# A change to a kernel

A Trainium2 kernel in Tile for eight cores. Each change is traced through the code before it is run; then its result is given, and at the end why.

## The inputs

From the reference program:

~~~python
D_MODEL = 2048
BATCH = 1
SEQ = 256
DEPTH = 1
GRID_W = 64
NA_HEADS = 16
NA_HEAD_DIM = 64
NA_WIDTH = NA_HEADS * NA_HEAD_DIM
WIN_ROWS = 8
WIN_COLS = 16
F_GROUPS = 4
F_GROUP_DIM = 256
F_WIDTH = F_GROUPS * F_GROUP_DIM
MIX_IN_WIDTH = 3 * NA_WIDTH + F_WIDTH
N_BRANCHES = 2
N_GROUPS = 4
EXPERTS_PER_GROUP = 8
N_EXPERTS = N_GROUPS * EXPERTS_PER_GROUP
TOP_K = 2
D_EXPERT = 512
EXPERT_BLOCK = 128
N_MOD = 6
EPS = 1e-6
NEG_INF = -1e30
kernel_name = 'hybrid_na_fnet_hmoe_encoder'
_drawn_inputs = setup_float32
def setup_float32(seed: int = 0) -> dict:
    key = jax.random.key(0)
    ks = jax.random.split(key, 24)
    L, D = DEPTH, D_MODEL
    return {
        'x': _normal(ks[0], (BATCH, SEQ, D), 1.0),
        'c': _normal(ks[1], (BATCH, D), 1.0),
        'norm1_g': 1.0 + _normal(ks[2], (L, D), 0.02),
        'norm2_g': 1.0 + _normal(ks[3], (L, D), 0.02),
        'ada_w': _normal(ks[4], (L, D, N_MOD * D), 0.5 * D ** -0.5),
        'ada_b': _normal(ks[5], (L, N_MOD * D), 0.02),
        'mix_in_w': _normal(ks[6], (L, D, MIX_IN_WIDTH), D ** -0.5),
        'na_rpb': _normal(ks[7], (L, NA_HEADS, 2 * WIN_ROWS - 1, 2 * WIN_COLS - 1), 0.1),
        'na_out_w': _normal(ks[8], (L, NA_WIDTH, D), NA_WIDTH ** -0.5),
        'fourier_out_w': _normal(ks[9], (L, F_WIDTH, D), F_WIDTH ** -0.5),
        'branch_gate_w': _normal(ks[10], (L, D, N_BRANCHES * D), D ** -0.5),
        'branch_gate_b': _normal(ks[11], (L, N_BRANCHES * D), 0.02),
        'mix_out_w': _normal(ks[12], (L, D, D), D ** -0.5),
        'router_group_w': _normal(ks[13], (L, D, N_GROUPS), D ** -0.5),
        'router_group_b': _normal(ks[14], (L, N_GROUPS), 0.01),
        'router_expert_w': _normal(ks[15], (L, D, N_EXPERTS), D ** -0.5),
        'router_expert_b': _normal(ks[16], (L, N_EXPERTS), 0.01),
        'expert_w_gate': _normal(ks[17], (L, N_EXPERTS, D, D_EXPERT), D ** -0.5),
        'expert_w_up': _normal(ks[18], (L, N_EXPERTS, D, D_EXPERT), D ** -0.5),
        'expert_w_down': _normal(ks[19], (L, N_EXPERTS, D_EXPERT, D), D_EXPERT ** -0.5),
        'final_g': 1.0 + _normal(ks[20], (D,), 0.02),
    }
def setup_float32(seed=0):
    import zlib
    import numpy as np
    out = dict(_drawn_inputs(seed))
    spreads = {}
    factors = {'norm1_g': 8.0,
     'norm2_g': 6.378,
     'ada_b': 3.294,
     'na_rpb': 8.0,
     'branch_gate_b': 8.0,
     'router_group_b': 8.0,
     'router_expert_b': 8.0,
     'final_g': 2.879}
    for name, (base, spread) in spreads.items():
        noise = np.random.default_rng([zlib.crc32(name.encode()), seed]).standard_normal(out[name].shape)
        drawn = base * np.exp(spread * noise) if base else spread * noise
        out[name] = jnp.asarray(drawn.astype(out[name].dtype))
    for name, factor in factors.items():
        out[name] = (out[name] * factor).astype(out[name].dtype)
    return out
def setup_inputs():
    return {k: jnp.asarray(v).astype(jnp.bfloat16) for k, v in setup_float32(0).items()}
~~~

## The kernel

This version passes the check below.

~~~python
import ml_dtypes
import numpy as np
import concourse.bass as bass
from concourse.libnrt import PhysicalAddress
from concourse.replica_groups import get_dma_mask_from_physical, logical_to_physical_core_id
from concourse import mybir
C = ("core_a", "core_b", "hbm")
GROUPS = [list(range(8))]
BF, F16, F32 = mybir.dt.bfloat16, mybir.dt.float16, mybir.dt.float32
ACT = mybir.ActivationFunctionType
ALU = mybir.AluOpType
AX = mybir.AxisListType
ET = mybir.EngineType
EPS = 1e-6
D = 2048
CAP = 64
KB = 1024
def input_shard_spec():
    return {
        "na_rpb": (None, C, None, None),
        "na_out_w": (None, None, C),
        "fourier_out_w": (None, None, C),
        "mix_out_w": (None, None, C),
        "router_group_w": (None, C, None),
        "router_expert_w": (None, C, None),
        "expert_w_gate": (None, C, None, None),
        "expert_w_up": (None, C, None, None),
        "expert_w_down": (None, C, None, None),
    }
def _tables():
    p = np.arange(128)
    t16 = np.stack([p, 127 - p, p % 64], 1)
    t16 = np.concatenate([np.broadcast_to(p, (128, 128)), t16], 1).astype(np.float32)
    q = np.arange(256)
    col = q % 64
    cs = np.clip(col - 8, 0, 48)
    ok = (col[None, :] >= cs[:, None]) & (col[None, :] < cs[:, None] + 16)
    mask = np.where(ok, 0.0, -1e30).astype(np.float32)
    mrev = mask[0:128, 0:64][::-1].astype(ml_dtypes.bfloat16)
    th = 2 * np.pi * ((np.outer(q, q) % 256) / 256.0)
    cf, sf = np.cos(th) / 16, np.sin(th) / 16
    def kp(a):
        return a.reshape(2, 128, -1).transpose(1, 0, 2).reshape(128, -1)
    f16 = np.concatenate([kp(cf), kp(-sf)], 1).astype(np.float16)
    return t16, mrev, f16
def kernel(tc, ins, outs):
    nc = tc.nc
    out = outs[0]
    pid = nc.partition_id()
    t16_np, mrev_np, f16_np = _tables()
    t16_d = nc.inline_tensor(t16_np)
    mrev_d = nc.inline_tensor(mrev_np)
    f16_d = nc.inline_tensor(f16_np)
    SYNC = mybir.DependencyInfo(mybir.DependencyClass.Sync, mybir.DependencyReason.DATA)
    with (
        tc.sbuf_pool(name="big", bufs=1) as big,
        tc.sbuf_pool(name="ms", bufs=1) as ms,
        tc.tile_pool(name="dr", bufs=1, space=bass.MemoryType.DRAM) as drp,
        tc.psum_pool(name="pp", bufs=6) as pp,
        tc.psum_pool(name="pq", bufs=1) as pqp,
        tc.manual_schedule(),
    ):
        def bt(name, shape, dt, off):
            return big.tile(shape, dt, name=name, offset=off * KB)
        def mt(name, shape, dt):
            return ms.tile(shape, dt, name=name)
        npb = [0]
        def ps(shape, dt=F32):
            npb[0] += 1
            return pp.tile(shape, dt, name=f"ps{npb[0]}", tag="b")
        I32 = mybir.dt.int32
        nr = [0]
        def rsqrt(ss, n):
            nr[0] += 1
            vh = mt(f"rv{nr[0]}", [128, n], F32)
            y = mt(f"ry{nr[0]}", [128, n], F32)
            t = mt(f"rt{nr[0]}", [128, n], F32)
            nc.vector.tensor_scalar(vh[:], ss, 1.0 / D, EPS, ALU.mult, ALU.add)
            nc.vector.tensor_scalar(y[:].bitcast(I32), vh[:].bitcast(I32), 1, None, ALU.logical_shift_right)
            nc.vector.tensor_scalar(y[:].bitcast(I32), y[:].bitcast(I32), -1.0, float(0x5F1FFFF9), ALU.mult, ALU.add)
            for c0, c1 in ((-0.703952253, 2.38924456 * 0.703952253), (-0.5, 1.5)):
                nc.vector.tensor_tensor(t[:], y[:], y[:], ALU.mult)
                nc.vector.scalar_tensor_tensor(t[:], t[:], c0, vh[:], ALU.mult, ALU.mult)
                nc.vector.scalar_tensor_tensor(y[:], t[:], c1, y[:], ALU.add, ALU.mult)
            return y
        epc = mt("epc", [128, 1], F32)
        nc.vector.memset(epc[:], EPS)
        dum = mt("dum", [128, 1], F32)
        nc.scalar.activation(dum[:], epc[:], ACT.Sqrt)
        def rsqrt_act(ss, n):
            nr[0] += 1
            y = mt(f"ry{nr[0]}", [128, n], F32)
            nc.scalar.activation(y[:], ss, ACT.Sqrt, scale=1.0 / D, bias=epc[:])
            nc.vector.reciprocal(y[:], y[:])
            return y
        hist = []
        side = pid % 2
        other = (pid + 1) % 2
        def wdma(o, i, depth=4, swap=False):
            n = o.shape[1] // 2
            for j, sl in enumerate((slice(0, n), slice(n, 2 * n))):
                src = i[:, bass.ds((other if j else side) * n, n)] if swap else i[:, sl]
                ins_ = nc.sync.dma_start(out=o[:, sl], in_=src)
                if len(hist) >= depth:
                    tc.add_manual_dep(ins_.ins, hist[-depth].ins.name, SYNC, reason="pace")
                hist.append(ins_)
        def kp(ap):
            return ap.rearrange("(k p) f -> p k f", p=128)
        def allgather(dst, src, pat):
            with tc.collective(replica_groups=GROUPS, shared_outs=[dst], sems=1) as cc:
                inc = cc.remote_dma_broadcast_einops(dst, src, remote_sem=cc.sems[0], repeat=pat)
                cc.wait_inc(cc.sems[0], inc, acquire=[dst])
        pm = mt("pm", [128, 4], F32)
        modall = mt("modall", [128, 8, 4], F32)
        va = mt("va", [128, 128], BF)
        vb = mt("vb", [48, 128], BF)
        t16 = mt("t16", [128, 131], F32)
        nc.scalar.dma_start(out=t16[:], in_=t16_d[:, :])
        nc.scalar.dma_start(out=vb[0:16, :], in_=ins["c"][0].rearrange("(a b) -> a b", b=128))
        nc.scalar.dma_start(out=vb[16:32, :], in_=ins["norm1_g"][0].rearrange("(a b) -> a b", b=128))
        nc.scalar.dma_start(out=vb[32:48, :], in_=ins["norm2_g"][0].rearrange("(a b) -> a b", b=128))
        nc.scalar.dma_start(out=va[0:96, :], in_=ins["ada_b"][0].rearrange("(a b) -> a b", b=128))
        z = bt("z", [2, 16, 64], BF, 142)
        nc.vector.memset(z[:], 0.0)
        nc.scalar.dma_start(out=z[:, 0:15, 16:47], in_=ins["na_rpb"][0])
        mrev = bt("mrev", [128, 1, 64], BF, 140)
        pd = drp.tile([2, 1024], BF, name="pd")
        bm = bt("bm", [128, 2, 384], BF, 154)
        nc.scalar.dma_start(out=va[96:128, :], in_=ins["branch_gate_b"][0].rearrange("(a b) -> a b", b=128))
        iota = t16[:, 0:64]
        ioc = t16[:, 130:131]
        onf = mt("onf", [128, 128], F32)
        nc.vector.memset(onf[:], 1.0)
        x = bt("x", [128, 2, D], BF, 0)
        for t in range(2):
            wdma(x[:, t, :], ins["x"][0, t * 128:t * 128 + 128, :])
        ada = ins["ada_w"][0]
        def load256(name, src, off, swap=False):
            w = bt(name, [128, 16, 256], BF, off)
            src = kp(src)
            for hf in range(2):
                wdma(w[:, hf * 8:hf * 8 + 8, :], src[:, bass.ds((other if hf else side) * 8, 8) if swap else slice(hf * 8, hf * 8 + 8), :])
            return w
        def load_ada(name, piece, off):
            return load256(name, ada[:, bass.ds(pid * 256 + piece * D, 256)], off)
        w_sc1 = load_ada("w_sc1", 1, 8)
        nc.sync.dma_start(out=pd[:], in_=z[:].rearrange("a b c -> a (b c)"))
        w_sh1 = load_ada("w_sh1", 0, 16)
        mi = ins["mix_in_w"][0]
        wqkvu = [bt(f"w{n}", [128, 8, 256], BF, 48 + 4 * i) for i, n in enumerate("qkvu")]
        for i, w in enumerate(wqkvu):
            wdma(w[:], kp(mi[bass.ds(side * 1024, 1024), bass.ds((pid // 2) * 256 + i * 1024, 256)]))
        wq, wk, wv, wu = wqkvu
        for h in range(2):
            st = 7 * 64 + 31 - 255
            win = pd[h:h + 1, st:st + 384]
            nc.sync.dma_start(out=bm[:, h, :], in_=bass.AP(tensor=win.tensor, offset=win.offset, ap=[[1, 128], [1, 384]]))
        nc.sync.dma_start(out=mrev[:, 0, :], in_=mrev_d[:, :])
        cfs = bt("cfs", [128, 2, 2, 256], F16, 152)
        nc.sync.dma_start(out=cfs[:].rearrange("p a b c -> p (a b c)"), in_=f16_d[:, :])
        fh = bt("fh", [128, 2, 256], F16, 164)
        bg = [load256(f"bg{b}", ins["branch_gate_w"][0][:, bass.ds(pid * 256 + b * D, 256)], 108 + 8 * b, True) for b in range(2)]
        wno = [bt("wnao", [128, 8, 256], BF, 124), bt("wfo", [128, 8, 256], BF, 128)]
        wdma(wno[0][:], kp(ins["na_out_w"][0]))
        wdma(wno[1][:], kp(ins["fourier_out_w"][0]))
        gb = mt("gb", [1, 2, 256], BF)
        for i, piece in enumerate((2, 5)):
            nc.sync.dma_start(out=gb[:, i, :], in_=ins["ada_b"][0:1, bass.ds(pid * 256 + piece * D, 256)])
        w_g1 = load_ada("w_g1", 2, 84)
        wout = load256("wout", ins["mix_out_w"][0], 132)
        xs = mt("xs", [128, 2, 256], BF)
        wr = mt("wr", [128, 2, 36], BF)
        nc.sync.dma_start(out=wr[:, :, 0:4], in_=kp(ins["router_group_w"][0]))
        nc.sync.dma_start(out=wr[:, :, 4:36], in_=kp(ins["router_expert_w"][0]))
        rb = mt("rb", [128, 36], BF)
        nc.sync.dma_start(out=rb[:, 0:4], in_=ins["router_group_b"][0].partition_broadcast(128))
        nc.sync.dma_start(out=rb[:, 4:36], in_=ins["router_expert_b"][0].partition_broadcast(128))
        w_sc2 = load_ada("w_sc2", 4, 68)
        w_sh2 = load_ada("w_sh2", 3, 76)
        fgb = mt("fgb", [128, 256], BF)
        nc.sync.dma_start(out=fgb[:], in_=ins["final_g"][bass.ds(pid * 256, 256)].partition_broadcast(128))
        idf = mt("idf", [128, 128], F32)
        idb = mt("idb", [128, 128], BF)
        tab = mt("tab", [128, 512], F16)
        id16, rev16, tri16, one16 = (tab[:, 128 * i:128 * i + 128] for i in range(4))
        nc.vector.tensor_scalar(idb[:], t16[:, 0:128], t16[:, 128:129], None, ALU.is_equal)
        nc.vector.tensor_scalar(idf[:], t16[:, 0:128], t16[:, 128:129], None, ALU.is_equal)
        nc.vector.tensor_scalar(id16, t16[:, 0:128], t16[:, 128:129], None, ALU.is_equal)
        nc.gpsimd.tensor_scalar(rev16, t16[:, 0:128], t16[:, 129:130], None, ALU.is_equal)
        nc.gpsimd.tensor_scalar(tri16, t16[:, 0:128], t16[:, 128:129], None, ALU.is_gt)
        nc.gpsimd.memset(one16, 1.0)
        pvb = ps([128, 48], BF)
        nc.tensor.transpose(pvb[:], vb[:], idb[0:48, 0:48])
        pva = ps([128, 128], BF)
        nc.tensor.transpose(pva[:], va[:], idb[:])
        vbt = mt("vbt", [128, 3, 16], F32)
        nc.vector.tensor_copy(vbt[:].rearrange("p a b -> p (a b)"), pvb[:])
        vat = mt("vat", [128, 8, 16], F32)
        nc.vector.tensor_copy(vat[:].rearrange("p a b -> p (a b)"), pva[:])
        xr = bt("xr", [128, 16, 256], F32, 24)
        ss = mt("ss", [128, 2], F32)
        for t in range(2):
            nc.scalar.activation(xr[:, 8 * t:8 * t + 8, :].rearrange("p a b -> p (a b)"), x[:, t, :], ACT.Square, accum_out=ss[:, t:t + 1])
        xT = []
        for g in range(4):
            pt = ps([128, 4, 256], BF)
            for t in range(2):
                for a in range(4):
                    k = 4 * g + a
                    nc.tensor.transpose(pt[:, a, t * 128:t * 128 + 128], x[:, t, k * 128:k * 128 + 128], idb[:])
            xT.append(pt)
        rs = rsqrt_act(ss[:], 2)
        cth = mt("cth", [128, 16], F32)
        nc.scalar.activation(cth[:], vbt[:, 0, :], ACT.Tanh, scale=0.5)
        dg = bt("dg", [128, 2, 128], F32, 165)
        prs = ps([128, 2, 128])
        for t in range(2):
            nc.vector.tensor_scalar(dg[:, t, :], idf[:], rs[:, t:t + 1], None, ALU.mult)
            nc.tensor.matmul(prs[:, t, :], onf[:], dg[:, t, :], start=True, stop=True)
        rsb = bt("rsb", [128, 1, 256], F32, 166)
        nc.vector.tensor_copy(rsb[:, 0, :], prs[:].rearrange("p a b -> p (a b)"))
        cnd = mt("cnd", [128, 16], F32)
        nc.vector.scalar_tensor_tensor(cnd[:], cth[:], 1.0, vbt[:, 0, :], ALU.add, ALU.mult)
        nc.vector.tensor_scalar(cnd[:], cnd[:], 0.5, None, ALU.mult)
        chl = mt("chl", [128, 16, 2], F16)
        nc.vector.tensor_copy(chl[:, :, 0], cnd[:])
        nc.vector.tensor_tensor(chl[:, :, 1], cnd[:], chl[:, :, 0], ALU.subtract)
        own = mt("own", [128, 8, 2], F32)
        nc.vector.tensor_copy(own[:], vat[:, :, bass.ds(pid * 2, 2)])
        nc.vector.tensor_copy(xs[:], x[:, :, bass.ds(pid * 256, 256)])
        own2 = mt("own2", [128, 2, 2], F32)
        nc.vector.tensor_copy(own2[:], vbt[:, 1:3, bass.ds(pid * 2, 2)])
        hb = mt("hb", [128, 4], F32)
        nc.vector.tensor_scalar(hb[:], own[:, 6:8, :].rearrange("p a b -> p (a b)"), 0.5, None, ALU.mult)
        def gemv_cols(wa, wb):
            p = ps([128, 4, 2])
            first = True
            for i, w in enumerate((wa, wb)):
                for k in range(16):
                    for j in range(2):
                        nc.tensor.matmul(p[:, i * 2 + j, :], w[:, k, j * 128:j * 128 + 128], chl[:, k, :],
                                         start=first, stop=(i == 1 and k == 15 and j == 1), skip_group_check=True)
                        first = False
            return p
        def mod_pair(p, dst, piece_sc, piece_sh, gain):
            m4 = mt(f"m4_{piece_sc}", [128, 2, 2], F32)
            nc.vector.tensor_reduce(m4[:].rearrange("p a b -> p (a b)"), p[:], AX.X, ALU.add)
            t2 = mt(f"m2_{piece_sc}", [128, 2], F32)
            nc.vector.tensor_tensor(t2[:], m4[:, 0, :], own[:, piece_sc, :], ALU.add)
            nc.vector.scalar_tensor_tensor(dst[:, 0:2], t2[:], 1.0, gain, ALU.add, ALU.mult)
            nc.vector.tensor_tensor(dst[:, 2:4], m4[:, 1, :], own[:, piece_sh, :], ALU.add)
        pg = gemv_cols(w_sc1, w_sh1)
        def scale_x(g):
            nc.vector.tensor_tensor(xr[:, bass.ds((other if g // 2 else side) * 8 + (g % 2) * 4, 4), :], xT[g][:], rsb[:].broadcast_to([128, 4, 256]), ALU.mult)
        scale_x(0)
        mod_pair(pg, pm, 1, 0, own2[:, 0, :])
        for g in range(1, 4):
            scale_x(g)
        allgather(modall[:], pm[:], "R p f -> S p R f")
        def warm(n, after=None):
            p = ps([128, 512])
            if after is not None:
                nc.tensor.matmul(p[:, 0:2], idf[:], after, start=True, stop=True)
            for i in range(n):
                nc.tensor.matmul(p[:], id16, tab[:], start=True, stop=True)
        warm(14)
        hhi = bt("hhi", [128, 16, 256], F16, 100)
        hlo = bt("hlo", [128, 8, 256], F16, 40)
        modl = mt("modl", [128, 8, 4], F32)
        def make_h(hf):
            nc.vector.tensor_copy(modl[:, 4 * hf:4 * hf + 4, :], modall[:, bass.ds((other if hf else side) * 4, 4), :])
            for g in range(4 * hf, 4 * hf + 4):
                sl = slice(2 * g, 2 * g + 2)
                for a in range(2):
                    k = 2 * g + a
                    nc.vector.tensor_scalar(xr[:, k, :], xr[:, k, :], modl[:, g, a:a + 1], modl[:, g, 2 + a:3 + a], ALU.mult, ALU.add)
                nc.scalar.copy(hhi[:, sl, :], xr[:, sl, :])
        make_h(0)
        for g in range(4):
            sl = slice(2 * g, 2 * g + 2)
            eng = nc.vector if g >= 2 else nc.gpsimd
            eng.tensor_tensor(hlo[:, sl, :], xr[:, sl, :], hhi[:, sl, :], ALU.subtract)
        half = bass.ds((pid % 2) * 128, 128)
        for i in range(2):
            nc.gpsimd.tensor_copy(fh[:, :, i * 128:i * 128 + 128], cfs[:, i, :, half])
        for h in range(2):
            nc.vector.tensor_tensor(bm[:, h].rearrange("p (a c) -> p a c", c=64), bm[:, h].rearrange("p (a c) -> p a c", c=64), mrev[:].broadcast_to([128, 6, 64]), ALU.add)
        rqk = bt("rqk", [128, 2, 256], F32, 172)
        rvu = bt("rvu", [128, 768], F16, 176)
        ag1 = bt("ag1", [128, 8, 2, 256], F16, 140)
        ag1_f = ag1[:].rearrange("p r a b -> p r (a b)")
        block = tc.collective(replica_groups=GROUPS, shared_outs=[rqk[:], rvu[:], ag1_f], sems=3)
        cc = block.__enter__()
        qk = bt("qk", [128, 2, 256], F32, 148)
        pq, pk, pv, pu = (ps([128, 2, 256]) for _ in range(4))
        def proj(p, w, h, first, last):
            for k in range(8):
                for j in range(2):
                    nc.tensor.matmul(p[:, j, :], w[:, k, j * 128:j * 128 + 128], h[:, k, :], start=(first and k == 0 and j == 0),
                                     stop=(last and k == 7 and j == 1), skip_group_check=True)
        for k in range(8):
            for p, w in ((pq, wq), (pk, wk)):
                for j in range(2):
                    nc.tensor.matmul(p[:, j, :], w[:, k, j * 128:j * 128 + 128], hhi[:, k, :], start=(k == 0 and j == 0), stop=False, skip_group_check=True)
        proj(pq, wq, hlo, False, True)
        proj(pk, wk, hlo, False, True)
        sc = [ps([128, 2, 256]) for _ in range(2)]
        for h in range(2):
            for t in range(2):
                nc.tensor.matmul(sc[h][:, t, :], rev16, bm[:, h, 128 - 128 * t:384 - 128 * t], start=(t == 0), stop=False, skip_group_check=True)
        proj(pu, wu, hhi, True, True)
        for k in range(8):
            for t in range(2):
                nc.tensor.matmul(pv[:, t, :], hhi[:, k, t * 128:t * 128 + 128], wv[:, k, :], start=(k == 0 and t == 0), stop=(k == 7 and t == 1), skip_group_check=True)
        sqk = bt("sqk", [128, 2, 256], F32, 170)
        svu = bt("svu", [128, 768], F16, 174)
        theirs, ours = bass.ds(other, 1), bass.ds(side, 1)
        nc.scalar.mul(sqk[:, 0:1, :], pq[:, theirs, :], 0.125)
        nc.vector.tensor_copy(sqk[:, 1:2, :], pk[:, theirs, :])
        nc.scalar.copy(svu[:, 256:768], pu[:].rearrange("p a b -> p (a b)"))
        nc.scalar.copy(svu[:, 0:256].rearrange("p (t f) -> p t f", t=2), pv[:, :, bass.ds(other * 128, 128)])
        if True:
            for arm in tc.SwitchCoreId([ET.Pool]):
                rank = arm.logical % 8
                mate = rank ^ 1
                phys = [logical_to_physical_core_id(arm.logical - rank + r, arm.node_id_4, trn_type="TRN2") for r in (rank, mate)]
                mask = get_dma_mask_from_physical(phys[0], phys[1])
                to = PhysicalAddress.from_phys(phys[1])
                for i, (d, sr_) in enumerate(((rqk, sqk), (rvu, svu))):
                    cc.remote_dma(d[:], sr_[:], remote_sem=cc.sems[i], pid=to.pnc, routing_id=to.rid, dma_engine_mask=mask)
                    cc.wait_inc(cc.sems[i], mask.bit_count(), acquire=[d[:]])
        nc.vector.scalar_tensor_tensor(qk[:, 0:1, :], pq[:, ours, :], 0.125, rqk[:, 0:1, :], ALU.mult, ALU.add)
        nc.vector.tensor_tensor(qk[:, 1:2, :], pk[:, ours, :], rqk[:, 1:2, :], ALU.add)
        p32 = bt("p32", [128, 2, 2, 256], F32, 156)
        p16 = bt("p16", [128, 2, 2, 256], F16, 160)
        pT = bt("pT", [128, 2, 2, 256], F16, 162)
        nmx = mt("nmx", [128, 2, 2], F32)
        zs = mt("zs", [128, 2, 2], F32)
        for t in range(2):
            for h in range(2):
                hs = slice(64 * h, 64 * h + 64)
                nc.tensor.matmul(sc[h][:, t, :], qk[hs, 0, t * 128:t * 128 + 128], qk[hs, 1, :], start=False, stop=True, skip_group_check=True)
        make_h(1)
        for h in range(2):
            nc.vector.tensor_reduce(nmx[:, h, :], sc[h][:], AX.X, ALU.max, negate=True)
            for t in range(2):
                nc.scalar.activation(p32[:, h, t, :], sc[h][:, t, :], ACT.Exp, bias=nmx[:, h, t:t + 1], accum_out=zs[:, h, t:t + 1])
        v = mt("v", [128, 2, 128], F16)
        uT = bt("uT", [128, 2, 256], F16, 150)
        nc.vector.tensor_tensor(uT[:], pu[:], rvu[:, 256:768].rearrange("p (j f) -> p j f", j=2), ALU.add)
        for h in range(2):
            nc.vector.reciprocal(zs[:, h, :], zs[:, h, :])
            for t in range(2):
                nc.vector.tensor_scalar(p16[:, h, t, :], p32[:, h, t, :], zs[:, h, t:t + 1], None, ALU.mult)
        nc.vector.tensor_tensor(v[:], pv[:, :, bass.ds(side * 128, 128)], rvu[:, 0:256].rearrange("p (t f) -> p t f", t=2), ALU.add)
        vs = bt("vs", [128, 2, 256], F16, 151)
        for t in range(2):
            p = ps([128, 256])
            for j in range(2):
                nc.tensor.matmul(p[:], uT[:, j, t * 128:t * 128 + 128], fh[:, j, :], start=(j == 0), stop=(j == 1))
            nc.scalar.copy(vs[:, t, 0:128], p[:, 0:128])
            nc.scalar.mul(vs[:, t, 128:256], p[:, 128:256], -1.0)
        gt = bt("gt", [128, 2, 2, 256], F32, 164)
        def gate(b, j):
            p = ps([128, 256])
            for k in range(16):
                nc.tensor.matmul(p[:], bg[b][:, k, j * 128:j * 128 + 128], hhi[:, k, :], start=(k == 0), stop=(k == 15))
            nc.scalar.activation(gt[:, b, j, :], p[:], ACT.Tanh, scale=0.5, bias=hb[:, b * 2 + j:b * 2 + j + 1])
        gate(0, 0)
        po = ps([128, 256])
        s1 = ms.tile([128, 2, 256], F16, name="s1", tag="s", bufs=2)
        for h in range(2):
            pt = ps([128, 2, 256], F16)
            for kt in range(2):
                for t in range(2):
                    nc.tensor.transpose(pt[:, kt, t * 128:t * 128 + 128], p16[:, h, t, kt * 128:kt * 128 + 128], id16)
            nc.vector.tensor_copy(pT[:, h], pt[:])
        for h in range(2):
            for kt in range(2):
                nc.tensor.matmul(po[64 * h:64 * h + 64, :], v[:, kt, 64 * h:64 * h + 64], pT[:, h, kt, :], start=(kt == 0), stop=(kt == 1))
        nc.vector.tensor_copy(s1[:, 0, :], po[:])
        py = ps([128, 256])
        for i in range(2):
            for t in range(2):
                nc.tensor.matmul(py[:], vs[:, t, i * 128:i * 128 + 128], cfs[:, i, t, :], start=(i == 0 and t == 0), stop=(i == 1 and t == 1))
        nc.scalar.copy(s1[:, 1, :], py[:])
        inc = cc.remote_dma_broadcast_einops(ag1_f, s1[:].rearrange("p a b -> p (a b)"), remote_sem=cc.sems[2], repeat="R p f -> S p R f")
        cc.wait_inc(cc.sems[2], inc, acquire=[ag1_f])
        block.__exit__(None, None, None)
        for b, j in ((1, 0), (0, 1), (1, 1)):
            gate(b, j)
        gbc = mt("gbc", [128, 2, 256], F32)
        gbc = mt("gbc", [128, 2, 256], F32)
        grow = [None, None]
        def gemv_rows(w, i):
            p = ps([2, 256])
            for k in range(16):
                nc.tensor.matmul(p[:], chl[:, k, :], w[:, k, :], start=(k == 0), stop=(k == 15))
            grow[i] = bt(f"grow{i}", [2, 256], F32, 42 if i == 0 else 47)
            nc.vector.tensor_copy(grow[i][:], p[:])
        def gate_bcast(i, f):
            p = ps([128, 256])
            nc.tensor.matmul(p[:], onf[0:2, :], grow[i][:], start=True, stop=False)
            nc.tensor.matmul(p[:], one16[0:1, :], gb[:, i, :], start=False, stop=True)
            nc.scalar.mul(gbc[:, i, :], p[:], f)
        s2 = ms.tile([128, 2, 256], F16, name="s2", tag="s", bufs=2)
        ab = bt("ab", [128, 2, 256], F32, 40)
        for j in range(2):
            p = ps([128, 2, 256])
            for b in range(2):
                for r in range(8):
                    nc.tensor.matmul(p[:, b, :], wno[b][:, r, j * 128:j * 128 + 128], ag1[:, r, b, :], start=(r == 0), stop=(r == 7))
            nc.vector.scalar_tensor_tensor(ab[:], gt[:, :, j, :], 1.0, p[:], ALU.add, ALU.mult)
            nc.vector.tensor_tensor(s2[:, j, :], ab[:, 0, :], ab[:, 1, :], ALU.add)
        ag2 = bt("ag2", [128, 8, 2, 256], F16, 148)
        allgather(ag2[:].rearrange("p r a b -> p r (a b)"), s2[:].rearrange("p a b -> p (a b)"), "R p f -> S p R f")
        gemv_rows(w_g1, 0)
        gate_bcast(0, 0.5)
        rp = mt("rp", [128, 79], F32)
        nc.vector.memset(rp[:, 78:79], 0.0)
        mod_pair(gemv_cols(w_sc2, w_sh2), rp[:, 74:78], 4, 3, own2[:, 1, :])
        x1 = mt("x1", [128, 2, 256], F32)
        px = ps([128, 2, 256])
        for t in range(2):
            for k in range(16):
                r, j = divmod(k, 2)
                nc.tensor.matmul(px[:, t, :], ag2[:, r, j, t * 128:t * 128 + 128], wout[:, k, :], start=(k == 0), stop=(k == 15))
        wrf = mt("wrf", [128, 2, 36], F32)
        nc.vector.tensor_copy(wrf[:], wr[:])
        pc0 = ps([36, 1])
        for j in range(2):
            nc.tensor.matmul(pc0[:], wrf[:, j, :], rp[:, 76 + j:77 + j], start=(j == 0), stop=(j == 1))
        nc.vector.tensor_copy(rp[0:36, 78:79], pc0[:])
        nc.vector.tensor_tensor(x1[:], px[:], gbc[:, 0:1, :].broadcast_to([128, 2, 256]), ALU.mult)
        nc.vector.tensor_tensor(x1[:], x1[:], xs[:], ALU.add)
        s3 = ms.tile([128, 512], F16, name="s3", tag="s", bufs=2)
        nc.vector.tensor_copy(s3[:], x1[:].rearrange("p t f -> p (t f)"))
        junk = bt("junk", [128, 256], F32, 47)
        for t in range(2):
            nc.scalar.activation(junk[:], x1[:, t, :], ACT.Square, accum_out=rp[:, 72 + t:73 + t])
        xaT = bt("xaT", [128, 2, 256], F32, 44)
        pt = ps([128, 2, 256])
        for j in range(2):
            for t in range(2):
                nc.tensor.transpose(pt[:, j, t * 128:t * 128 + 128], x1[:, t, j * 128:j * 128 + 128], idf[:])
            nc.vector.tensor_scalar(xaT[:, j, :], pt[:, j, :], rp[:, 74 + j:75 + j], None, ALU.mult)
        pl = ps([128, 2, 36])
        for t in range(2):
            for j in range(2):
                nc.tensor.matmul(pl[:, t, :], xaT[:, j, t * 128:t * 128 + 128], wrf[:, j, :], start=(j == 0), stop=(j == 1))
        nc.vector.tensor_copy(rp[:, 0:72], pl[:].rearrange("p t f -> p (t f)"))
        agx = bt("agx", [128, 8, 2, 256], F16, 156)
        agr = bt("agr", [128, 8, 79], F32, 164)
        agx_f = agx[:].rearrange("p r a b -> p r (a b)")
        with tc.collective(replica_groups=GROUPS, shared_outs=[agx_f, agr[:]], sems=2) as cc:
            i1 = cc.remote_dma_broadcast_einops(agx_f, s3[:], remote_sem=cc.sems[0], repeat="R p f -> S p R f")
            i2 = cc.remote_dma_broadcast_einops(agr[:], rp[:], remote_sem=cc.sems[1], repeat="R p f -> S p R f")
            cc.wait_inc(cc.sems[1], i2, acquire=[agr[:]])
            cc.wait_inc(cc.sems[0], i1, acquire=[agx_f])
        once = [168, 172, 176, 180]
        ring = list(range(0, 140, 4))
        ring = ring[:10] + ring[12:]
        nch = [0]
        def chunk(shape, src):
            i = nch[0]
            nch[0] += 1
            w = bt(f"ch{i}", shape, BF, once[i] if i < 4 else ring[(i - 4) % len(ring)])
            wdma(w[:], src)
            return w
        chunks = []
        for e in range(4):
            wg, wu_ = kp(ins["expert_w_gate"][0, e]), kp(ins["expert_w_up"][0, e])
            wd = ins["expert_w_down"][0, e].rearrange("(k p) f -> p k f", p=128)
            gu = []
            for kc in range(4):
                sl = slice(kc * 4, kc * 4 + 4)
                gu.append((chunk([128, 4, 512], wg[:, sl, :]), chunk([128, 4, 512], wu_[:, sl, :])))
            chunks.append((gu, [chunk([128, D], wd[:, f, :]) for f in range(4)]))
        S = mt("S", [128, 75], F32)
        nc.vector.tensor_reduce(S[:, 72:74], agr[:, :, 72:74].rearrange("p r f -> p f r"), AX.X, ALU.add)
        nc.vector.tensor_reduce(S[:, 74:75], agr[:, :, 78:79].rearrange("p r f -> p f r"), AX.X, ALU.add)
        scol = mt("scol", [36, 128], F32)
        nc.scalar.copy(scol[:], S[0:36, 74:75].broadcast_to([36, 128]))
        pcst = ps([128, 36])
        nc.tensor.matmul(pcst[:], scol[:], idf[0:36, 0:36], start=True, stop=True)
        nc.vector.tensor_reduce(S[:, 0:72], agr[:, :, 0:72].rearrange("p r f -> p f r"), AX.X, ALU.add)
        r2 = rsqrt(S[:, 72:74], 2)
        cst = mt("cst", [128, 36], F32)
        nc.vector.tensor_tensor(cst[:], pcst[:], rb[:], ALU.add)
        lg = mt("lg", [128, 2, 36], F32)
        for t in range(2):
            nc.vector.scalar_tensor_tensor(lg[:, t, :], S[:, t * 36:t * 36 + 36], r2[:, t:t + 1], cst[:], ALU.mult, ALU.add)
        gm = mt("gm", [128, 2], F32)
        nc.vector.tensor_reduce(gm[:], lg[:, :, 0:4], AX.X, ALU.max)
        def bc(ap, n):
            return ap.unsqueeze(2).broadcast_to([128, 2, n])
        oh = mt("oh", [128, 2, 4], F32)
        nc.vector.tensor_tensor(oh[:], lg[:, :, 0:4], bc(gm[:], 4), ALU.is_equal)
        ge = mt("ge", [128, 2, 4], F32)
        nc.vector.tensor_tensor(ge[:], lg[:, :, 0:4], bc(gm[:], 4), ALU.subtract)
        nc.scalar.activation(ge[:], ge[:], ACT.Exp)
        gz = mt("gz", [128, 2], F32)
        nc.vector.tensor_reduce(gz[:], ge[:], AX.X, ALU.add)
        nc.vector.tensor_scalar(oh[:], oh[:], -1.0, 1e30, ALU.add, ALU.mult)
        sel = mt("sel", [128, 2, 32], F32)
        for t in range(2):
            nc.vector.tensor_tensor(sel[:, t, :].rearrange("p (g e) -> p g e", g=4), lg[:, t, 4:36].rearrange("p (g e) -> p g e", g=4),
                                    oh[:, t, :].unsqueeze(2).broadcast_to([128, 4, 8]), ALU.add)
        m1 = mt("m1", [128, 2], F32)
        m2 = mt("m2", [128, 2], F32)
        o1 = mt("o1", [128, 2, 32], F32)
        o2 = mt("o2", [128, 2, 32], F32)
        nc.vector.tensor_reduce(m1[:], sel[:], AX.X, ALU.max)
        nc.vector.tensor_tensor(o1[:], sel[:], bc(m1[:], 32), ALU.is_equal)
        nc.vector.scalar_tensor_tensor(sel[:], o1[:], -1e30, sel[:], ALU.mult, ALU.add)
        nc.vector.tensor_reduce(m2[:], sel[:], AX.X, ALU.max)
        nc.vector.tensor_tensor(o2[:], sel[:], bc(m2[:], 32), ALU.is_equal)
        w2 = mt("w2", [128, 2], F32)
        w1 = mt("w1", [128, 2], F32)
        nc.vector.tensor_tensor(w2[:], m2[:], m1[:], ALU.subtract)
        nc.scalar.activation(w2[:], w2[:], ACT.Exp)
        nc.vector.scalar_tensor_tensor(w1[:], w2[:], 1.0, gz[:], ALU.add, ALU.mult)
        nc.vector.reciprocal(w1[:], w1[:])
        nc.vector.tensor_tensor(w2[:], w2[:], w1[:], ALU.mult)
        warm(10, gm[:])
        a2s = mt("a2s", [128, 8, 4], F32)
        nc.gpsimd.tensor_copy(a2s[:], agr[:, :, 74:78])
        mine = bass.ds(pid * 4, 4)
        s32 = mt("s32", [128, 2, 32], F32)
        nc.vector.tensor_tensor(s32[:], o1[:], o2[:], ALU.add)
        s32h = mt("s32h", [128, 2, 32], F16)
        nc.vector.tensor_copy(s32h[:], s32[:])
        pos = ps([128, 2, 32])
        nc.tensor.matmul(pos[:, 0, :], tri16, s32h[:, 0, :], start=True, stop=True)
        nc.tensor.matmul(pos[:, 1, :], one16, s32h[:, 0, :], start=True, stop=False)
        nc.tensor.matmul(pos[:, 1, :], tri16, s32h[:, 1, :], start=False, stop=True)
        pcnt = ps([1, 32])
        for t in range(2):
            nc.tensor.matmul(pcnt[:], one16[:, 0:1], s32h[:, t, :], start=(t == 0), stop=(t == 1))
        poss = mt("poss", [128, 2, 4], F32)
        nc.vector.tensor_copy(poss[:], pos[:, :, mine])
        sr = mt("sr", [128, 2, 4], F32)
        nc.vector.tensor_tensor(sr[:], s32[:, :, mine], bc(r2[:], 4), ALU.mult)
        G = bt("G", [128, 2, 4, CAP], F16, 148)
        for t in range(2):
            for e in range(4):
                nc.vector.tensor_scalar(G[:, t, e, :], iota, poss[:, t, e:e + 1], sr[:, t, e:e + 1], ALU.is_equal, ALU.mult)
        pc = mt("pc", [128, 2, 2, 32], F16)
        nc.vector.tensor_copy(pc[:, 0], pos[:])
        c2 = mt("c2", [128, 2, 32], F32)
        nc.gpsimd.tensor_tensor(c2[:], o1[:], bc(w1[:], 32), ALU.mult)
        c3 = mt("c3", [128, 2, 32], F32)
        nc.gpsimd.tensor_tensor(c3[:], o2[:], bc(w2[:], 32), ALU.mult)
        nc.gpsimd.tensor_tensor(pc[:, 1], c2[:], c3[:], ALU.add)
        xg = bt("xg", [128, 16, 4 * CAP], BF, 140)
        for g in range(8):
            p = ps([128, 2, 4 * CAP])
            for a in range(2):
                for t in range(2):
                    nc.tensor.matmul(p[:, a, :], agx[:, g, t, a * 128:a * 128 + 128], G[:, t].rearrange("p e s -> p (e s)"), start=(t == 0), stop=(t == 1))
            for a in range(2):
                if a:
                    nc.scalar.activation(xg[:, 2 * g + a, :], p[:, a, :], ACT.Identity, scale=agr[:, g, 74 + a:75 + a], bias=agr[:, g, 76 + a:77 + a])
                else:
                    nc.vector.tensor_scalar(xg[:, 2 * g + a, :], p[:, a, :], agr[:, g, 74 + a:75 + a], agr[:, g, 76 + a:77 + a], ALU.mult, ALU.add)
        most = mt("most", [1, 1], mybir.dt.int32)
        nc.vector.tensor_reduce(most[:], pcnt[:], AX.X, ALU.max)
        pcT = bt("pcT", [128, 2, 256], F16, 164)
        nc.vector.memset(pcT[:], 0.0)
        pt = ps([32, 2, 256], F16)
        for i in range(2):
            for t in range(2):
                nc.tensor.transpose(pt[:, i, t * 128:t * 128 + 128], pc[:, i, t, :], id16)
        nc.vector.tensor_copy(pcT[0:32], pt[:])
        E = bt("E", [128, 32, 64], F16, 152)
        nc.gpsimd.tensor_copy(E[:], id16[:, 0:32].unsqueeze(2).broadcast_to([128, 32, 64]))
        CmT = bt("CmT", [128, 16, 256], F16, 176)
        def build_combine(pr):
            for r in range(8):
                e0 = 4 * r + 2 * pr
                p = ps([128, 2, 256])
                nc.tensor.matmul(p[:].rearrange("p a b -> p (a b)"), E[:, e0:e0 + 2, :].rearrange("p a b -> p (a b)"),
                                 pcT[:].rearrange("p a b -> p (a b)"), start=True, stop=True)
                pw = bt(f"pw{e0}", [128, 256], F32, 165 + r % 2)
                nc.scalar.copy(pw[:], p[:, 1, :])
                nc.vector.scalar_tensor_tensor(CmT[:, 2 * r + pr, :], p[:, 0, :], ioc, pw[:], ALU.is_equal, ALU.mult)
        recv = [bt(f"recv{i}", [128, 8, 256], BF, 168 + 4 * i) for i in range(2)]
        moe = [pqp.tile([128, 256], F32, name=f"moe{t}") for t in range(2)]
        zer = mt("zer", [128, 256], BF)
        nc.gpsimd.memset(zer[:], 0.0)
        for t in range(2):
            nc.tensor.matmul(moe[t][:], idb[:], zer[:], start=True, stop=True)
        def exchange(lo, hi, pr):
            dst = recv[pr][lo:hi]
            with tc.collective(replica_groups=GROUPS, shared_outs=[dst], sems=1) as cc:
                inc = cc.remote_dma_broadcast_einops(dst, Y[pr][lo:hi, :].rearrange("p (s f) -> p s f", s=8), remote_sem=cc.sems[0], rearrange="R p S f -> S p R f")
                cc.wait_inc(cc.sems[0], inc, acquire=[dst])
        Y = []
        def beyond_capacity():
            cwm = mt("cwm", [128, 2, 4], F32)
            banks = [ps([128, 2, 256]) for _ in range(4)]
            nc.vector.scalar_tensor_tensor(cwm[:], poss[:], float(CAP), pc[:, 1, :, mine], ALU.is_ge, ALU.mult)
            dgr = bt("dgr", [128, 2, 128], F16, 46)
            for t in range(2):
                nc.vector.tensor_scalar(dgr[:, t, :], idf[:], r2[:, t:t + 1], None, ALU.mult)
            xt = bt("xt", [128, 16, 256], BF, 52)
            for g in range(8):
                p = banks[g % 4]
                for a in range(2):
                    for t in range(2):
                        nc.tensor.matmul(p[:, a, t * 128:t * 128 + 128], agx[:, g, t, a * 128:a * 128 + 128], dgr[:, t, :], start=True, stop=True)
                for a in range(2):
                    nc.vector.tensor_scalar(xt[:, 2 * g + a, :], p[:, a, :], a2s[:, g, a:a + 1], a2s[:, g, 2 + a:3 + a], ALU.mult, ALU.add)
            acc = bt("acc", [128, 2, D], F32, 60)
            nc.vector.memset(acc[:], 0.0)
            nw = [0]
            def wload(shape, src):
                w = bt(f"ov{nw[0]}", shape, BF, 76 + 4 * (nw[0] % 3))
                nw[0] += 1
                nc.gpsimd.dma_start(out=w[:], in_=src)
                return w
            for e in range(4):
                srcs = [kp(ins["expert_w_gate"][0, e]), kp(ins["expert_w_up"][0, e])]
                oth = bt(f"oth{e}", [128, 2, 256], F32, 40)
                oac = bt(f"oac{e}", [128, 4, 256], BF, 44)
                for i in range(2):
                    for kc in range(4):
                        for gi in range(2):
                            w = wload([128, 4, 256], srcs[gi][:, kc * 4:kc * 4 + 4, i * 256:i * 256 + 256])
                            for kk in range(4):
                                for f in range(2):
                                    nc.tensor.matmul(banks[gi][:, f, :], w[:, kk, f * 128:f * 128 + 128], xt[:, kc * 4 + kk, :],
                                                     start=(kc == 0 and kk == 0 and f == 0), stop=(kc == 3 and kk == 3), skip_group_check=True)
                    nc.scalar.activation(oth[:], banks[0][:], ACT.Tanh, scale=0.5)
                    nc.vector.scalar_tensor_tensor(oth[:], oth[:], 1.0, banks[0][:], ALU.add, ALU.mult)
                    nc.vector.scalar_tensor_tensor(oac[:, 2 * i:2 * i + 2, :], oth[:], 0.5, banks[1][:], ALU.mult, ALU.mult)
                wdsrc = kp(ins["expert_w_down"][0, e])
                for c in range(4):
                    w = wload([128, 4, 512], wdsrc[:, :, c * 512:c * 512 + 512])
                    for t in range(2):
                        p = banks[2 + t][:].rearrange("p a b -> p (a b)")
                        for f in range(4):
                            nc.tensor.matmul(p, oac[:, f, t * 128:t * 128 + 128], w[:, f, :], start=(f == 0), stop=(f == 3))
                        a = acc[:, t, c * 512:c * 512 + 512]
                        nc.vector.scalar_tensor_tensor(a, p, cwm[:, t, e:e + 1], a, ALU.mult, ALU.add)
            snd = bt("snd", [128, 8, 2, 256], BF, 52)
            for t in range(2):
                nc.vector.tensor_copy(snd[:, :, t, :], acc[:, t, :].rearrange("p (s f) -> p s f", s=8))
            rcv = bt("rcv", [128, 8, 512], BF, 76)
            with tc.collective(replica_groups=GROUPS, shared_outs=[rcv[:]], sems=1) as cc:
                inc = cc.remote_dma_broadcast_einops(rcv[:], snd[:].rearrange("p s a b -> p s (a b)"), remote_sem=cc.sems[0], rearrange="R p S f -> S p R f")
                cc.wait_inc(cc.sems[0], inc, acquire=[rcv[:]])
            for t in range(2):
                for r in range(8):
                    nc.tensor.matmul(moe[t][:], idb[:], rcv[:, r, t * 256:t * 256 + 256], start=False, stop=False, skip_group_check=True)
        def combine(lo, hi, pr, last=False, ts=(0, 1), rs_=range(8)):
            for t in ts:
                for r in rs_:
                    nc.tensor.matmul(moe[t][:], CmT[lo:hi, 2 * r + pr, t * 128:t * 128 + 128], recv[pr][lo:hi, r, :],
                                     start=False, stop=last and r == 7, skip_group_check=True)
        for e in range(4):
            gu, wd = chunks[e]
            p = ps([128, 8, CAP])
            for kc in range(4):
                for gi in range(2):
                    w = gu[kc][gi]
                    for kk in range(4):
                        for f in range(4):
                            nc.tensor.matmul(p[:, gi * 4 + f, :], w[:, kk, f * 128:f * 128 + 128], xg[:, kc * 4 + kk, e * CAP:(e + 1) * CAP],
                                             start=(kc == 0 and gi == 0 and kk == 0 and f == 0), stop=(kc == 3 and gi == 1 and kk == 3 and f == 3), skip_group_check=True)
            th = ms.tile([128, 4, CAP], F32, name=f"th{e}", tag="th", bufs=2)
            act = ms.tile([128, 4, CAP], BF, name=f"act{e}", tag="act", bufs=2)
            nc.scalar.activation(th[:], p[:, 0:4, :], ACT.Tanh, scale=0.5)
            nc.vector.scalar_tensor_tensor(th[:], th[:], 1.0, p[:, 0:4, :], ALU.add, ALU.mult)
            nc.vector.scalar_tensor_tensor(act[:], th[:], 0.5, p[:, 4:8, :], ALU.mult, ALU.mult)
            if e == 2:
                w_g2 = bt("w_g2", [128, 16, 256], BF, 52)
                g2src = kp(ada[:, bass.ds(pid * 256 + 5 * D, 256)])
                for hf in range(2):
                    wdma(w_g2[:, hf * 8:hf * 8 + 8, :], g2src[:, hf * 8:hf * 8 + 8, :])
                combine(0, 128, 0)
            if e == 3:
                combine(0, 64, 1)
            if e < 2:
                build_combine(e)
            lo = 64 * (e % 2)
            if e % 2 == 0:
                Y.append(bt(f"Y{e // 2}", [128, D], BF, 148 + 2 * e))
            py = [ps([128, 512]) for _ in range(2)]
            for f in range(4):
                for c in range(2):
                    for h in range(2):
                        cc = 2 * h + c
                        nc.tensor.matmul(py[c][64 * h:64 * h + 64, :], act[:, f, :], wd[f][:, cc * 512:cc * 512 + 512], start=(f == 0), stop=(f == 3))
            if e == 0:
                cnt = nc.values_load(most[0:1, 0:1], min_val=0, max_val=256)
            if e == 1:
                with tc.If(cnt > CAP):
                    beyond_capacity()
            for c in range(2):
                for h in range(2):
                    cc = 2 * h + c
                    dst = Y[e // 2][lo:lo + 64, cc * 512:cc * 512 + 512]
                    if c:
                        nc.scalar.copy(dst, py[c][64 * h:64 * h + 64, :])
                    else:
                        nc.vector.tensor_copy(dst, py[c][64 * h:64 * h + 64, :])
            if e:
                exchange(*((0, 128, 0), (0, 64, 1), (64, 128, 1))[e - 1])
        fa = [bt(f"fa{t}", [128, 8, 129], F32, 140 + 5 * t) for t in range(2)]
        for t in range(2):
            nc.gpsimd.memset(fa[t][:], 0.0)
        nc.scalar.activation(dum[:], epc[:], ACT.Sqrt)
        pg2 = ps([128, 256])
        nc.tensor.matmul(pg2[:], one16[0:1, :], gb[:, 1, :], start=True, stop=False)
        for k in range(16):
            nc.tensor.matmul(pg2[:], chl[:, k, 0:1].broadcast_to([128, 128]), w_g2[:, k, :], start=False, stop=(k == 15))
        nc.scalar.copy(gbc[:, 1, :], pg2[:])
        combine(64, 128, 1, True, (0,))
        combine(64, 128, 1, True, (1,))
        junk2 = bt("junk2", [128, 256], F32, 158)
        x2 = bt("x2", [128, 2, 256], F32, 156)
        fs = [mt(f"fs{t}", [128, 129], F32) for t in range(2)]
        for t in range(2):
            nc.vector.tensor_tensor(x2[:, t, :], moe[t][:], gbc[:, 1, :], ALU.mult)
            nc.vector.tensor_tensor(x2[:, t, :], x2[:, t, :], x1[:, t, :], ALU.add)
            nc.scalar.activation(junk2[:], x2[:, t, :], ACT.Square, accum_out=fs[t][:, 128:129])
            nc.vector.tensor_tensor(fs[t][:, 0:128].bitcast(BF), x2[:, t, :], fgb[:], ALU.mult)
        with tc.collective(replica_groups=GROUPS, shared_outs=[fa[0][:], fa[1][:]], sems=2) as cc:
            for arm in tc.SwitchCoreId([ET.Pool]):
                rank = arm.logical % 8
                phys = [logical_to_physical_core_id(arm.logical - rank + r, arm.node_id_4, trn_type="TRN2") for r in range(8)]
                masks = [get_dma_mask_from_physical(ph, phys[0]) for ph in phys]
                to = PhysicalAddress.from_phys(phys[0])
                for t in range(2):
                    cc.remote_dma(fa[t][:, rank, :], fs[t][:], remote_sem=cc.sems[t], pid=to.pnc, routing_id=to.rid, dma_engine_mask=masks[rank])
                if rank == 0:
                    for t in range(2):
                        cc.wait_inc(cc.sems[t], sum(m.bit_count() for m in masks), acquire=[fa[t][:]])
        ot = bt("ot", [128, 2, 8, 256], BF, 160)
        for t in range(2):
            sf = mt(f"sf{t}", [128, 1], F32)
            nc.vector.tensor_reduce(sf[:], fa[t][:, :, 128:129].rearrange("p r t -> p t r"), AX.X, ALU.add)
            sf = rsqrt_act(sf[:], 1)
            for hf in range(2):
                sl = slice(4 * hf, 4 * hf + 4)
                nc.vector.tensor_scalar(ot[:, t, sl], fa[t][:].bitcast(BF)[:, sl, 0:256], sf[:], None, ALU.mult)
                nc.sync.dma_start(out=out[0, t * 128:t * 128 + 128, hf * 1024:hf * 1024 + 1024], in_=ot[:, t, sl].rearrange("p r f -> p (r f)"))
~~~

## The check

Each version is built for the chip and then run in the instruction-level simulator with its race detector on. The run must end, and the outputs must be finite and agree with the reference within bounds. A version can fail by a data race, a semaphore race, a deadlock, NaN or inf, wrong values, a read of memory that it has not written, or a refusal by the build. The simulator fills memory that was never written with NaN and refuses most reads of bytes that still belong to an earlier tile. Tile gives a tile its slot at its first write; tiles of one tag take their slots in the order in which the code first writes them, while other ready work may be reordered; a deadlock over slots is found when the kernel is built.

## Change 1, to the kernel above

~~~diff
--- before.py
+++ after.py
@@ -658,6 +658,7 @@
                 for r in rs_:
                     nc.tensor.matmul(moe[t][:], CmT[lo:hi, 2 * r + pr, t * 128:t * 128 + 128], recv[pr][lo:hi, r, :],
                                      start=False, stop=last and r == 7, skip_group_check=True)
+        dup = bt("dup", [64, 8, 256], F16, 164)
         for e in range(4):
             gu, wd = chunks[e]
             p = ps([128, 8, CAP])
@@ -684,6 +685,8 @@
             if e < 2:
                 build_combine(e)
             lo = 64 * (e % 2)
+            if e == 2:
+                nc.vector.tensor_copy(dup[:], CmT[64:128].rearrange("p (r i) t -> p r i t", i=2)[:, :, 1, :])
             if e % 2 == 0:
                 Y.append(bt(f"Y{e // 2}", [128, D], BF, 148 + 2 * e))
             py = [ps([128, 512]) for _ in range(2)]
@@ -691,12 +694,24 @@
                 for c in range(2):
                     for h in range(2):
                         cc = 2 * h + c
-                        nc.tensor.matmul(py[c][64 * h:64 * h + 64, :], act[:, f, :], wd[f][:, cc * 512:cc * 512 + 512], start=(f == 0), stop=(f == 3))
+                        w = wd[f][:, cc * 512:cc * 512 + 512]
+                        if e == 3:
+                            w = wd[f][:, c * 1024:c * 1024 + 1024].rearrange("p (s h f) -> p s h f", s=4, h=2)[:, :, h, :]
+                        nc.tensor.matmul(py[c][64 * h:64 * h + 64, :], act[:, f, :], w, start=(f == 0), stop=(f == 3))
             if e == 0:
                 cnt = nc.values_load(most[0:1, 0:1], min_val=0, max_val=256)
             if e == 1:
                 with tc.If(cnt > CAP):
                     beyond_capacity()
+            if e == 3:
+                yc = bt("yc", [128, 8, 128], BF, 148)
+                nc.vector.tensor_copy(yc[:, 0:4, :], py[0][:].rearrange("p (s f) -> p s f", s=4))
+                nc.scalar.copy(yc[:, 4:8, :], py[1][:].rearrange("p (s f) -> p s f", s=4))
+                rc = bt("rc", [128, 8, 128], BF, 168)
+                with tc.collective(replica_groups=GROUPS, shared_outs=[rc[:]], sems=1) as cc:
+                    inc = cc.remote_dma_broadcast_einops(rc[:], yc[:], remote_sem=cc.sems[0], rearrange="R p S f -> S p R f")
+                    cc.wait_inc(cc.sems[0], inc, acquire=[rc[:]])
+                continue
             for c in range(2):
                 for h in range(2):
                     cc = 2 * h + c
@@ -706,7 +721,7 @@
                     else:
                         nc.vector.tensor_copy(dst, py[c][64 * h:64 * h + 64, :])
             if e:
-                exchange(*((0, 128, 0), (0, 64, 1), (64, 128, 1))[e - 1])
+                exchange(*((0, 128, 0), (0, 64, 1))[e - 1])
         fa = [bt(f"fa{t}", [128, 8, 129], F32, 140 + 5 * t) for t in range(2)]
         for t in range(2):
             nc.gpsimd.memset(fa[t][:], 0.0)
@@ -716,8 +731,12 @@
         for k in range(16):
             nc.tensor.matmul(pg2[:], chl[:, k, 0:1].broadcast_to([128, 128]), w_g2[:, k, :], start=False, stop=(k == 15))
         nc.scalar.copy(gbc[:, 1, :], pg2[:])
-        combine(64, 128, 1, True, (0,))
-        combine(64, 128, 1, True, (1,))
+        for t in range(2):
+            for h in range(2):
+                for i in range(8):
+                    c = dup[:, i, t * 128:t * 128 + 128] if h == 0 else CmT[64:128, 2 * i + 1, t * 128:t * 128 + 128]
+                    nc.tensor.matmul(moe[t][:, h * 128:h * 128 + 128], c, rc[64 * h:64 * h + 64, i, :],
+                                     start=False, stop=(i == 7 and h == 1), skip_group_check=True)
         junk2 = bt("junk2", [128, 256], F32, 158)
         x2 = bt("x2", [128, 2, 256], F32, 156)
         fs = [mt(f"fs{t}", [128, 129], F32) for t in range(2)]
~~~

### Trace

1. Hunks, in order.
 - `dup = bt("dup", [64, 8, 256], F16, 164)`: 8·256·2 = 4096 B, bytes 164–168 KB, named before the expert loop.
 - At e == 2, a vector copy from the odd slots of `CmT[64:128]` to `dup`.
 - At e == 3, the down-projection operand becomes a strided view of `wd[f]`, filling the same `py` banks.
 - At e == 3, `yc` (128×8×128 BF, 2 KB at 148) is filled, sent in a new collective with one semaphore into `rc` (2 KB at 168), then `continue`.
 - The tuple given to `exchange` loses its third entry.
 - The two `combine(64, 128, 1, True, ...)` calls become 32 matmuls into column halves of `moe[t]`.

2. Does `dup` collide with anything at 164–168? `pcT` takes 164–165 (2·256·2 = 1024 B) and `pw` takes 165–167. Both are used only in `build_combine`, called under `if e < 2`. `dup` is first written at e == 2, and a tile takes its slot at its first write, so its early naming reserves nothing. `ot` at 160 spans 8 KB, to 168, and does overlap `dup`. It is written after x2, which depends on the final matmuls that read `dup`. Closed by that dependence.

3. Are the contents of `dup` right? `build_combine(1)` fills `CmT[:, 2 * r + 1, :]` at e == 1, from experts 4r+2 and 4r+3. Rows 64–127 therefore belong to expert 4r+3. The view `"p (r i) t -> p r i t", i=2` indexed at 1 selects slot 2r+1, shape [64, 8, 256], equal to `dup`. The copy moves partitions 64–127 to 0–63. The passing code already moves between these halves, in `dst = Y[e // 2][lo:lo + 64, ...]` from `py[c][64 * h:...]`. It is an SBUF-to-SBUF copy on the Vector engine in a single dtype.

4. The weight view at e == 3: `wd[f][:, c * 1024:c * 1024 + 1024]` splits into s = 4, h = 2, f = 128. For c = 0, h = 0 the columns are 0–127, 256–383, 512–639 and 768–895. For c = 1, h = 1 the last run is 1920–2047. Each moving operand has 4·128 = 512 elements, matching the 512 columns of `py`, one full bank. The rhs is 3-D and the output 2-D; whether the builder demands equal ranks is not printed. The counts agree.

5. Column tiles in `py[c]`: h = 0 writes partitions 0–63 and h = 1 writes 64–127, both with K = 128. They are on disjoint quadrants, as in the existing loop. `start=(f == 0)` clears only the written quadrants, so neither half clears the other.

6. `yc`: row 64h + slot, shard s, column f holds Y3[slot, 256s + 128h + f]. Bank 0 supplies shards 0–3 and bank 1 shards 4–7; together they write all 128·8·128 elements before the send. Its bytes 148–150 overlap Y[0] (148–152), whose last reader is the exchange at e == 1. The later `fa[1]` spans 145 to 149.03 KB and overlaps `yc`. That memset follows the send in the code, and Tile orders it as a write after a read of overlapping bytes, with generated semaphores. No waiting cycle appears: the send does not depend on `fa`.

7. `rc` at 168–170 overlaps recv[0]. The last reader of recv[0] is `combine(0, 128, 0)` at e == 2, before the e == 3 collective is traced. `shared_outs=[rc[:]]` declares the remote write, and `cc.wait_inc(cc.sems[0], inc, acquire=[rc[:]])` gates the readers. The block uses one semaphore, `cc.sems[0]`. The internals of readiness signalling are not printed.

8. Removed waits: the third exchange went, together with its only readers, `combine(64, 128, 1, ...)`. The tuple is now indexed only at e = 1 and e = 2, giving 0 and 1, because e == 3 continues. Y[1] rows 64–127 are neither written nor read. recv[1] rows 0–63 are still consumed by `combine(0, 64, 1)`.

9. Final sums, values: `rc[64h + slot, i, :]` is core i's expert 3 output for column half h of the own shard. For h = 0 the stationary operand is `dup[:, i, ...]` on partitions 0–63; for h = 1 it is `CmT[64:128, 2 * i + 1, ...]` on 64–127. Each pair starts at matching partitions. The output columns are 0–127 and 128–255. The has_written bits were set by the zero matmul with `start=True`, so all 32 matmuls accumulate. F16 against BF operands already occurs in `combine`. The arithmetic is right.

10. Final sums, hardware placement. Run t = 0: h = 0, i = 0…7 reads contraction partitions 0–63, the row tile at 0, into `moe[0][:, 0:128]`. Next, h = 1, i = 0…7 reads partitions 64–127, the row tile at 64, into `moe[0][:, 128:256]`. `moe[0]` is 256 fp32, 1 KB, in one bank, and both write all four quadrants. Can the eighth and ninth matmuls overlap? The Trainium skill's TensorE page says matmuls on distinct row groups run concurrently, starting about 4 ns apart. Queue order therefore does not keep their writes apart. The skill's PSUM page says different row tiles may not access one bank at the same time, and measures PSUM_COLLISION at four or more fp32 columns; disjoint columns do not help, since the unit is bank × quadrant. Here 128 columns are written.

11. Does something order those two? Tile gives two TensorE instructions queue order only, with no semaphore, which is insufficient across row tiles. No instruction lies between i = 7 of h = 0 and i = 0 of h = 1. `skip_group_check=True` adds no wait. Contrast the score matmuls: `qk[hs, ...]` alternates row tiles but writes `sc[h]`, a separate bank per row tile. In the previous final combine, every matmul used partitions 64–127, one row tile. The earlier `combine(0, 64, 1)` was separated from it by waits: the final combine waited for the third exchange, which sent copies of the down-projection results issued after `combine(0, 64, 1)`. The question stays open against the change.

12. t = 1 repeats it in `moe[1]`. The passage from t = 0, h = 1 to t = 1, h = 0 changes bank and is harmless. `stop` is set only on the last matmul of h = 1; per the skill, last_mm has no effect on the data, so the values read are unaffected.

13. Weighing: layout, lifetimes, collective and values all close. The remaining fault is certain in the code order: adjacent TensorE writes from row tiles 0 and 64 into one PSUM bank, with nothing ordering them. A smaller risk is the 3-D moving operand at build. The forecast is a PSUM bank conflict reported as a data race, with some chance that the detector accepts TensorE queue order.

Verdict before the run: it fails with a data race (chance of passing: 30 in 100).

### Result

The version failed with a data race.

~~~text
concourse.bass_interp.WorkerRaceCondition: Worker process crashed during simulation: 1 (exit code 1), 2 (exit code 1), 3 (exit code 1), 4 (exit code 1), 5 (exit code 1), 6 (exit code 1), 7 (exit code 1)
Worker 1 raised bass_rust.PsumBankConflict: PSUM bank conflict (core 0): PE WRITE(moe0_3272) and the earlier PE WRITE(moe0_3272) both use PSUM bank 6, partitions 0-31, and nothing orders them: the earlier instruction is PE instruction #2305 and engine PE is only synchronized with PE instructions through #2255. PSUM collision: two Tensor Engine matmuls from different row tiles (stationary operands at SBUF partitions 0 and 64, tiling mode 64x128) write the same PSUM bank quadrant (partitions 0-127 and 0-127) without ordering. The PE array runs different row tiles of one tiling mode concurrently; [cut]
Prior Instruction I-5029 :  PE Matmult out=[dt.float32@moe0_3272_set:[[256, 128], [1, 128]]] in=[dt.bfloat16@rc_4993_set+896:[[1024, 64], [1, 128]], dt.float16@dup_3278_set+1792:[[2048, 64], [1, 128]]] start_tensor_calc=False stop_tensor_calc=False tile_size=(64, 128) tile_position=(0, 0) ldweights=False  layer=timed_kernel
Current Instruction I-5030 :  PE Matmult out=[dt.float32@moe0_3272_set+128:[[256, 128], [1, 128]]] in=[dt.bfloat16@rc_4993_set+65536:[[1024, 64], [1, 128]], dt.float16@CmT_3269_set+262400:[[4096, 64], [1, 128]]] start_tensor_calc=False stop_tensor_calc=False tile_size=(64, 128) tile_position=(64, 0) ldweights=False  layer=timed_kernel
Prior Instruction Traceback:
File "kernel.py", line 738, in kernel
nc.tensor.matmul(moe[t][:, h * 128:h * 128 + 128], c, rc[64 * h:64 * h + 64, i, :],
~~~

## Trying a fix

Steps 10 and 11 found this: prior I-5029 reads `dup` at row tile 0, current I-5030 reads `CmT` at row tile 64, and both write bank 6 of `moe[0]` unordered. `moe[1]` repeats it. Each row tile needs its own bank; one new tile serves h = 1 for both t.

~~~diff
--- before.py
+++ after.py
@@ -732,11 +732,14 @@
             nc.tensor.matmul(pg2[:], chl[:, k, 0:1].broadcast_to([128, 128]), w_g2[:, k, :], start=False, stop=(k == 15))
         nc.scalar.copy(gbc[:, 1, :], pg2[:])
+        ph = ps([128, 2, 128])
         for t in range(2):
             for h in range(2):
                 for i in range(8):
                     c = dup[:, i, t * 128:t * 128 + 128] if h == 0 else CmT[64:128, 2 * i + 1, t * 128:t * 128 + 128]
-                    nc.tensor.matmul(moe[t][:, h * 128:h * 128 + 128], c, rc[64 * h:64 * h + 64, i, :],
-                                     start=False, stop=(i == 7 and h == 1), skip_group_check=True)
+                    o = ph[:, t, :] if h else moe[t][:, 0:128]
+                    nc.tensor.matmul(o, c, rc[64 * h:64 * h + 64, i, :],
+                                     start=(h == 1 and i == 0), stop=(i == 7), skip_group_check=True)
         junk2 = bt("junk2", [128, 256], F32, 158)
+        hx = bt("hx", [128, 2, 128], F32, 159)
         x2 = bt("x2", [128, 2, 256], F32, 156)
         fs = [mt(f"fs{t}", [128, 129], F32) for t in range(2)]
@@ -744,4 +747,6 @@
             nc.vector.tensor_tensor(x2[:, t, :], moe[t][:], gbc[:, 1, :], ALU.mult)
             nc.vector.tensor_tensor(x2[:, t, :], x2[:, t, :], x1[:, t, :], ALU.add)
+            nc.vector.tensor_tensor(hx[:, t, :], ph[:, t, :], gbc[:, 1, 128:256], ALU.mult)
+            nc.vector.tensor_tensor(x2[:, t, 128:256], x2[:, t, 128:256], hx[:, t, :], ALU.add)
             nc.scalar.activation(junk2[:], x2[:, t, :], ACT.Square, accum_out=fs[t][:, 128:129])
             nc.vector.tensor_tensor(fs[t][:, 0:128].bitcast(BF), x2[:, t, :], fgb[:], ALU.mult)
~~~

The final sums now write `moe[t]` only from row tile 0 and `ph` only from row tile 64. `ph` reuses one of the six `pp` slots, so no bank is added. Its product with the gate is added to columns 128 to 255, one PSUM input per instruction. `hx` fills 159 to 160 KB, between `junk2` and `ot`. The main risk is a fault later in the run that the stop hid; the sums themselves agree. Chance of passing: 85 in 100.

The patched version passed the check.

The pass confirms that with `ph` the final sums run to the end with right values; it was not run on a chip. The patch cures the fault and keeps the one exchange through `rc`. It gives up one accumulator for all 256 columns: the product with `ph` and its addition are extra Vector work for each t. "Each row tile needs its own bank" is too strong: a real wait between the halves would also do.

## Why change 1 failed

The rule, from the Trainium skill's PSUM page: different row tiles of one tiling mode run concurrently and may not write one bank × quadrant unordered, and disjoint columns do not help. Before the change, both final `combine` calls read partitions 64–127, so one row tile made all the final writes. The skill page measured such writes raising PSUM_COLLISION (1004) at four or more columns, so a chip would likely be harmed too; this kernel was not run there.

The trace in hindsight. The forecast was right. Steps 10 and 11 decided it and hold. The result settles the doubt left in step 13: the detector does not accept TensorE queue order between writes from different row tiles of one tiling mode to one bank × quadrant. It also shows that the build accepted the 3-D moving operand of step 4, since simulation reached the final matmuls. The pass of the patched version showed no second fault behind this one in the layout, the collective or the values.

Step 2 is wrong in one detail: `pcT` is not used only in `build_combine`, since it is also cleared and filled before the expert loop. The step also leaves out `agr`, among the earlier tiles on those bytes. All of these uses come before `dup` is written at e == 2, so its conclusion stands.

To carry over. When matmuls of less than full height write PSUM, list each one's tiling mode, its start partition in SBUF and its output bank and quadrants: those from different row tiles of one tiling mode that write the same quadrant of one bank need separate banks or quadrants, one row tile, or real ordering, even on disjoint columns.
